# A change to a kernel

A Trainium2 kernel in raw Bass. Each change is traced through the code before it is run; then its result is given, and at the end why.

## The inputs

From the reference program:

~~~python
D_MODEL = 1024
BATCH = 1
SEQ = 128
DEPTH = 2
DEC_BATCH = 1
DEC_SEQ = 256
PAST_LEN = 128
GRID_W = 64
N_HEADS = 4
DK = D_MODEL // 8
DV = D_MODEL // 4
DK_TOT = N_HEADS * DK
DV_TOT = N_HEADS * DV
GATE_RANK = 16
GATE_TAU = 16.0
CHUNK = 64
N_GLA = (DEPTH + 1) // 2
N_MLSTM = DEPTH // 2
GLA_IN = 2 * DK_TOT + 2 * DV_TOT + 2 * GATE_RANK
MLSTM_IN = 2 * DK_TOT + 2 * DV_TOT + 4 * N_HEADS
N_GROUPS = 4
EXPERTS_PER_GROUP = 8
N_EXPERTS = N_GROUPS * EXPERTS_PER_GROUP
D_EXPERT = D_MODEL // 4
TOP_K_IN_GROUP = 2
DN_ALPHA = (2.0 * DEPTH) ** 0.25
DN_BETA = (8.0 * DEPTH) ** -0.25
LN_EPS = 1e-5
kernel_name = "hybrid_gla_mlstm_hmoe_diffusion_step"
F32 = jnp.float32
~~~

The reference program's inputs, by name, type and shape:

~~~text
x_prompt: float32 [1, 128, 1024]
x_sample: float32 [1, 256, 1024]
state_gla_S: float32 [1, 1, 2, 4, 128, 256]
state_mlstm_C: float32 [1, 1, 2, 4, 128, 256]
state_mlstm_n: float32 [1, 1, 2, 4, 128]
state_mlstm_m: float32 [1, 1, 2, 4]
c: float32 [1, 1024]
c_ctx: float32 [1024]
gla_w_in: float32 [1, 1024, 3104]
gla_w_gate: float32 [1, 2, 16, 512]
gla_b_gate: float32 [1, 2, 512]
gla_norm_g: float32 [1, 1024]
gla_w_out: float32 [1, 1024, 1024]
mlstm_w_in: float32 [1, 1024, 3088]
mlstm_b_gates: float32 [1, 4, 4]
mlstm_norm_g: float32 [1, 1024]
mlstm_w_out: float32 [1, 1024, 1024]
adaln_w: float32 [2, 1024, 6144]
adaln_b: float32 [2, 6144]
ln_g: float32 [2, 2, 1024]
ln_b: float32 [2, 2, 1024]
moe_w_group: float32 [2, 1024, 4]
moe_b_group: float32 [2, 4]
moe_w_expert: float32 [2, 1024, 32]
moe_b_expert: float32 [2, 32]
moe_w_gate: float32 [2, 32, 1024, 256]
moe_w_up: float32 [2, 32, 1024, 256]
moe_w_down: float32 [2, 32, 256, 1024]
~~~

## The kernel

This version passes the check below. Parts that the changes do not touch are left out, as marked.

~~~python
from contextlib import ExitStack
import numpy as np
import concourse.bass as bass
from concourse import mybir
F32 = mybir.dt.float32
BF16 = mybir.dt.bfloat16
I32 = mybir.dt.int32
ALU = mybir.AluOpType
ACT = mybir.ActivationFunctionType
AX = mybir.AxisListType.X
P = 128
D = 1024
KD = D // P
DEPTH = 2
N_CTX, N_LAT = 128, 256
N = N_CTX + N_LAT
NT = N // P
GRID_W = 64
H = 4
DK, DV = 128, 256
MV = DV // P
RANK = 16
TAU = 16.0
CH = 64
NCH = N // CH
NGRP, EPG = 4, 8
NE = NGRP * EPG
DE = 256
FE = DE // P
EPS = 1e-5
ALPHA = (2.0 * DEPTH) ** 0.25
CAP = 64
NS = 2 * N
NSP = NS + CAP
MAXJ = N // CAP - 1
MAXL = (NS - 1) // CAP
SC = NS // P
G = 2
PIECE = 2048
NPAIR = NE // G
FAR = NE * CAP
BLOCKS = N // CAP
CT = 4
MODN = PIECE // CT
MROUNDS = 6 * D // PIECE
BIG = 3.0e38
SMALL_W = 4 * DEPTH * KD + 2 * KD + KD // 2 * (N_LAT // GRID_W + GRID_W) + KD * 2 * RANK + 2 * H + DEPTH * KD * (NGRP + NE)
TINY_W = 2 + 4 + DEPTH * (NGRP + NE)
STREAMS = ((0, 0, N_CTX), (1, N_CTX, N))
G_OUT = 2
PIECES = [("mod", 0, i) for i in range(12)] + [("in", 0, 0, j) for j in range(3)]
# ... lines 52 to 59 left out
PIECES += [("mod", 1, i) for i in range(18, 24)]
N_EARLY = len(PIECES)
PIECES += [("exp", 0, e, j) for e in range(NE) for j in range(3)]
PIECES += [("in", 1, h, j) for h in range(H) for j in range(3)]
PIECES += [("out", 1, q, j) for q in range(G_OUT) for j in range(3)]
PIECES += [("exp", 1, e, j) for e in range(NE) for j in range(3)]
AT = {what: divmod(n, 3) for n, what in enumerate(PIECES)}
EXP_AT = [AT["exp", l, 0, 0][0] for l in range(DEPTH)]
assert all(AT["exp", l, 0, 0][1] == 0 and EXP_AT[l] % G == 0 for l in range(DEPTH))
MOD_BANK = {(0, 0): 2, (0, 1): 3, (0, 2): 4, (1, 0): 4, (1, 1): 4, (1, 2): 4}
AFTER = ((0, 3), (1, 0), (1, 3))
OUT_K = (4, 2, 2)
PIECE_OF = (0, 0, 0, 0, 1, 1, 2, 2)
OUT_BANK = (6, 7, 2, 3, 5, 7)
HALF = D // 2
N_STATES = 10
FILL = (((), (3,), (5,), (6, 7)), (2, 4))
CHAIN = {(1, 0): (2, 3, 4, 5), (1, 1): (5, 4, 3, 2), (0, 0): (0, 1), (0, 1): (1, 0)}
def chain_steps(dirs):
    out = []
    for s in range(4):
        for lat, d in CHAIN:
            if d in dirs and s < len(CHAIN[lat, d]):
                out.append((lat, d, s, CHAIN[lat, d][s], (not lat) or s < 3))
    return out
def state_places(l):
    past, out = {}, []
    for lat, d, s, n, more in chain_steps((0, 1)):
        if more:
            key = (6 + n % 2, 0)
            out.append((key, past.get(key)))
            past[key] = len(out) - 1
    return out
def is_neg(v):
    return isinstance(v, int) and v < 0
def backbone_step(nc, A, O):
    ctx = ExitStack()
    with ctx:
        def sb(name, shape, dt=F32):
            return ctx.enter_context(nc.sbuf_tensor(name, shape, dt))
        def sem(name):
            return ctx.enter_context(nc.semaphore(name))
        bank = [ctx.enter_context(nc.psum_tensor(f"bank{i}", [P, 512], F32)) for i in range(8)]
        ring = sb("ring", [P, G, 3, PIECE])
        small = sb("small", [P, SMALL_W])
        tiny = sb("tiny", [H, TINY_W])
        small_at, tiny_at = [0], [0]
        def packed(tile, at, parts, *dims):
            size = int(np.prod(dims))
            v = tile[0:parts, at[0]:at[0] + size]
            at[0] += size
            if len(dims) == 2:
                v = v.rearrange("p (a b) -> p a b", a=dims[0])
            if len(dims) == 3:
                v = v.rearrange("p (a b c) -> p a b c", a=dims[0], b=dims[1])
            return v
# ... lines 116 to 155 left out
        eidx = sb("eidx", [MAXL, MAXJ, NE])
        colq = sb("colq", [P, NPAIR])
        colw = sb("colw", [P, 1])
        e64 = sb("e64", [P, NE])
        rank_f = sb("rank_f", [MAXL, 1])
        ROWS = 2 * 2 * D
        REGION = 19372 + D + ROWS
# ... lines 163 to 181 left out
        slot_i = early[:, 0:NS].bitcast(I32)
        post = early[:, 2 * NS:2 * NS + 3 * HALF].rearrange("p (a b) -> p a b", a=3)
        qT = part("mix", 2, N)
        kT = part("mix", 2, N)
# ... lines 186 to 200 left out
        def heads(e, y):
            v = e.rearrange("p (d h) n -> p d h n", d=2)
            return v[:, :, 0:1, :] if y == 0 else v[:, :, 1:H, :]
# ... lines 204 to 233 left out
        ctmp = part("moe", N)
        sg = part("moe", DE)
        hid = part("moe", DE)
        hidT = part("moe", FE, G * CAP)
        xs = part("moe", KD, G * CAP)
        lgt = part("moe", NT, NGRP + NE)
        R = {n: sb("r_" + n, [P, NT]) for n in ("gmax", "gpm", "gsum", "gw", "m1", "m2", "pm", "dd", "den", "s1", "s2")}
# ... lines 241 to 252 left out
        prod = part("moe", NT, NE)
        early_i = early[:, NS:NS + NPAIR + NE].bitcast(I32)
        mb = sb("mb", [P, NT, NE], BF16)
        cnt = sb("cnt", [P, NE])
# ... lines 257 to 267 left out
        xlisti = sb("xlisti", [1, 2 * MAXL + 1], I32)
        S = {n: sem(n) for n in (
            "small_in", "c_in", "x_in", "state_in", "consts", "sc_zero", "silu_c", "mod_sb", "mod_cols", "mod_ready", "h_ready",
            "bias_in", "gate_st", "xtok_in", "post_in", "rows_in", "z_acc", "ln_var", "ln_std", "ln_coef", "hat_a", "hat_d", "turn_a", "turn_d",
            "ht_a", "ht_d", "x_new", "y_a", "y_d",
            "pj_ready", "pj_free", "gates_in", "logit_sb", "gate_sp", "gate_d", "e_ready",
            "scaled", "am_sum", "kt_ready", "kt_sb", "sc_ready", "am_ready", "num_ready", "ds_ready",
            "state_ready", "hvar", "hstd", "hcoef", "hnorm", "og_ready", "rd_ready", "num_cp",
            "fin_state",
            "rt_ready", "list_col", "list_row", "gexp_in", "gexp", "assign", "ranks", "slots", "lists", "diag_ready", "xg_ready", "qrow_ready",
            "cw_ready", "cw_step", "comb_done", "acc_done", "xs_ready", "gu_ready", "sg_ready", "hid_ready", "ht_ready", "ht_sb", "ya_ready", "yb_ready", "ya_sb", "yb_sb",
            "rows_ready", "rows_out", "weight_ready", "exp_in", "exp_out", "colps", "colsb", "y_out", "m_out", "fin_m",
            "dve_step", "act_step", "pool_step", "heads_done", "wgt_in", "v_ones", "wgate_in")}
        spread_in = [sem(f"spread_in{b}") for b in range(2)]
        out_state = [sem(f"out_state{b}") for b in range(2)]
        used = [sem(f"used{j}") for j in range(3)]
        landed = [[sem(f"landed{u}_{j}") for j in range(3)] for u in range(G)]
        X = [{n: sem(f"x{n}{l}") for n in ("l0", "l1", "l2", "xs", "u0", "gu", "sg", "hid", "ht", "hts", "ya", "yb", "yas", "ybs", "cw", "ws", "cb")} for l in range(DEPTH)]
        SMALL = [(small[:, :], A["small"]), (tiny[:, :], A["tiny"])]
        N_SMALL = 16 * len(SMALL)
        N_CONST = 19
        PJ_HEAD = 2 + NT
        PJ_FRONT = [1 + 2 * H, 1]
        N_PJ_L0 = PJ_FRONT[0] + H * (PJ_HEAD + MV) + 2 * NT + 2 * KD + 4
        PJ_END, PJ_QK = [], []
        for l in range(DEPTH):
            n = l * N_PJ_L0 + PJ_FRONT[l]
            PJ_END.append([n + (h + 1) * PJ_HEAD + max(h - 1, 0) * MV for h in range(H)])
            PJ_QK.append([PJ_END[l][h] - PJ_HEAD + 2 for h in range(H)])
        row_store = nc.dram_tensor("row_store", [H, 2, 2, N], F32).ap()
        gate_store = nc.dram_tensor("gate_store", [2 * DEPTH, 2, D], F32).ap()
        def den_at(t):
            return (t + 1) % NT
        block = ctx.enter_context(nc.Block())
        @block.sync
        def _(sp):
            sp.dma_start(cT[:, :, :], A["cT"]).then_inc(S["c_in"], 16)
            def load(what, src, width=PIECE):
                g, j = AT[what]
                if g >= G:
                    sp.wait_ge(used[j], g - G + 1)
                sp.dma_start(ring[:, g % G, j, 0:width], src).then_inc(landed[g % G][j], 16)
            for what in PIECES:
                kind, l, n = what[0:3]
                if kind == "mod":
                    load(what, A["w_mod"][l * MROUNDS * KD + n])
                    if (l, n) == (0, 5):
                        sp.dma_start(xT[:, :, :], A["xT"]).then_inc(S["x_in"], 16)
                    if (l, n) == (0, 17):
                        sp.dma_start(st0[:, :, 0:DV], A["st_gla"]).then_inc(S["state_in"], 16)
                    continue
                if kind == "in":
                    load(what, A["w_in"][(l * H + n) * 3 + what[3]])
                    continue
                if kind == "out":
                    at = sum(OUT_K[:what[3]])
                    load(what, A["w_out"][l * G_OUT + n, :, at * HALF:(at + OUT_K[what[3]]) * HALF], OUT_K[what[3]] * HALF)
                    continue
                if n > 0 or what[3] > 0:
                    continue
                g0 = EXP_AT[l]
                if l == 0:
                    sp.wait_ge(S["heads_done"], 1)
                    sp.dma_start(st0[:, :, :], A["st_ml"]).then_inc(S["state_in"], 16)
                assert g0 % G == 0
                p0 = l * NE // G
                def bring(i, u, j):
                    sp.dma_start(ring[:, u, j, :], A["w_moe"][bass.ds((l * NE + G * i + u) * 3 + j, 1)].rearrange("a p n -> p (a n)"))\
                      .then_inc(landed[u][j], 16)
                def up_weights(i):
                    for u in range(G):
                        sp.wait_ge(used[0], G * i + (g0 + u - G + 1))
                        bring(i, u, 0)
                    if isinstance(i, int) and i == 0:
                        sp.wait_ge(used[1], g0)
                    else:
                        sp.wait_ge(S["gu_ready"], i + p0)
                    for u in range(G):
                        bring(i, u, 1)
                def down_weights(i):
                    if not (isinstance(i, int) and i == 0):
                        sp.wait_ge(S["yb_ready"], i + p0)
                    for u in range(G):
                        if isinstance(i, int) and i == 0:
                            sp.wait_ge(used[2], g0 + u - G + 1)
                        bring(i, u, 2)
                up_weights(0)
                down_weights(0)
                up_weights(1)
                with sp.Fori(2, NE // G) as i:
                    up_weights(i)
                    down_weights(i - 1)
                down_weights(NE // G - 1)
                sp.wait_ge(S["lists"], l + 1)
                n_ext = sp.value_load(xlisti[0:1, 2 * MAXL:2 * MAXL + 1], min_val=0, max_val=MAXL)
                with sp.If(n_ext > 0):
                    with sp.Fori(0, n_ext) as i:
                        e = sp.value_load(xlisti[0:1, bass.ds(i, 1)], min_val=0, max_val=NE - 1)
                        for j, freed in enumerate(("u0", "gu", "yb")):
                            sp.wait_ge(X[l][freed], i + 1)
                            sp.dma_start(ring[:, 0, j, :],
                                         A["w_moe"][bass.ds((e + l * NE) * 3 + j, 1)].rearrange("a p n -> p (a n)"))\
                              .then_inc(X[l][f"l{j}"], 16)
                sp.wait_ge(used[2], g0 + NE)
            for t in range(NT):
                sp.wait_ge(S["y_a"], t + 1)
                sp.dma_start(O["y"][:, t, 0:HALF], xtok[:, t, 0:HALF]).then_inc(S["y_out"], 16)
                sp.wait_ge(S["y_d"], t + 1)
                sp.dma_start(O["y"][:, t, HALF:D], xtok[:, t, HALF:D]).then_inc(S["y_out"], 16)
            sp.wait_ge(S["y_out"], 16 * 2 * NT)
        @block.gpsimd
        def _(pool):
            steps = [0]
            def own(ins):
                steps[0] += 1
                ins.then_inc(S["pool_step"], 1)
                pool.wait_ge(S["pool_step"], steps[0])
            def bring_bias(l, r):
                pool.dma_start(biasrow, A["modbias"][l * MROUNDS + r]).then_inc(S["bias_in"], 16)
            def store_gate(l, y):
                n = l * MROUNDS + 1 + y
                pool.wait_ge(S["mod_sb"], n + 1)
                for i in range(2):
                    c = 2 * y + i
                    pool.dma_start(gate_store[2 * l + y, :, i * HALF:(i + 1) * HALF], modrow[c * P // CT:c * P // CT + 2, :])\
                        .then_inc(S["gate_st"], 16)
            def bring_rows(x):
                pool.wait_ge(S["gate_st"], 32 * (x + 1))
                pool.dma_start(gate_row[:, :, :], gate_store[x:x + 1].broadcast_to([P, 2, D])).then_inc(S["rows_in"], 16)
                pool.dma_start(ln_row[:, :, :], A["lnrows"][x:x + 1].broadcast_to([P, 2, D])).then_inc(S["rows_in"], 16)
            def affine(x):
                pool.wait_ge(S["rows_in"], 32 * (x + 1))
                for t in range(NT):
                    pool.wait_ge(S["hat_a"], x * NT + t + 1)
                    pool.wait_ge(S["hat_d"], x * NT + t + 1)
                    own(pool.tensor_tensor(xtok[:, t, :], ztok[:, t, :], ln_row[:, 0, :], ALU.mult))
                    own(pool.tensor_tensor(xtok[:, t, :], xtok[:, t, :], ln_row[:, 1, :], ALU.add))
                    pool.sem_inc(S["x_new"], 1)
            bring_bias(0, 0)
            ready = lambda ins: ins.then_inc(S["consts"], 1)
# ... lines 408 to 444 left out
            for j in range(MAXJ):
                ins = pool.memset(jcap[:, j, :], float(CAP * (j + 1)))
            ready(ins)
            for e in range(NE):
                ins = pool.memset(eidx[:, :, e:e + 1], float(e))
            ready(ins)
            col_i, e_i = early_i[:, 0:NPAIR], early_i[:, NPAIR:NPAIR + NE]
            own(pool.iota(col_i, pattern=[[G * CAP, NPAIR]], base=0, channel_multiplier=1))
            own(pool.tensor_copy(colq[:, :], col_i))
            own(pool.tensor_copy(colw[0:CAP, :], colq[0:CAP, 0:1]))
            own(pool.tensor_scalar(colw[CAP:P, :], colq[CAP:P, 0:1], float(-CAP), None, ALU.add))
            ready(pool.tensor_scalar(rank_f[:, :], colq[0:MAXL, 0:1], 1.0, None, ALU.add))
            own(pool.iota(e_i, pattern=[[CAP, NE]], base=0, channel_multiplier=0))
            ready(pool.tensor_copy(e64[:, :], e_i))
            ready(pool.memset(am[:, :, :], 0.0))
# ... lines 460 to 499 left out
            for t in range(NT):
                pool.wait_ge(S["hat_a"], 3 * NT + t + 1)
                own(pool.tensor_tensor(xtok[:, t, 0:HALF], ztok[:, t, 0:HALF], ln_row[:, 0, 0:HALF], ALU.mult))
                pool.tensor_tensor(xtok[:, t, 0:HALF], xtok[:, t, 0:HALF], ln_row[:, 1, 0:HALF], ALU.add).then_inc(S["y_a"], 1)
            pool.wait_ge(S["fin_m"], 1)
            pool.dma_start(O["new_n"], nfin[:, :]).then_inc(S["m_out"], 16)
# ... lines 506 to 510 left out
        def _(pe):
            n_pj = [0]
            def pj():
                n = n_pj[0]
                n_pj[0] += 1
                if n >= 2:
                    pe.wait_ge(S["pj_free"], n - 1)
                return bank[n % 2]
            read_pieces = []
            def mm(out, lhsT, rhs, start, stop):
                ins = pe.matmul(out, lhsT, rhs, start=start, stop=stop, skip_group_check=True)
                if read_pieces and start and not stop:
                    ins.then_inc(used[read_pieces.pop()], 1)
                return ins
            n_ds = [0]
            def piece(*what):
                gg, j = AT[what]
                pe.wait_ge(landed[gg % G][j], 16 * (gg // G + 1))
                return ring[:, gg % G, j, :]
            def mod_piece(l, i):
                r, k = divmod(i, KD)
                j = AT["mod", l, i][1]
                w = piece("mod", l, i).rearrange("p (c n) -> p c n", c=CT)
                b = bank[MOD_BANK[l, r]]
                for c in range(CT):
                    ins = pe.matmul(b[c * P // CT:(c + 1) * P // CT, :], scT[:, k, :], w[:, c, :],
                                    start=k == 0, stop=k == KD - 1, skip_group_check=True)
                    if c == 0 and read_pieces:
                        ins.then_inc(used[read_pieces.pop()], 1)
                ins.then_inc(used[j], 1)
            def mod_turn(l, r):
                pe.wait_ge(S["mod_sb"], l * MROUNDS + r + 1)
                b = bank[MOD_BANK[l, r]]
                for c in range(MODN // P):
                    ins = pe.transpose(b[:, c * P:(c + 1) * P], modrow[:, c * P:(c + 1) * P], ident[:, :])
                ins.then_inc(S["mod_cols"], 1)
# ... lines 547 to 569 left out
            def project(l, h, n):
                project_half(l, h, 2 * n)
                project_half(l, h, 2 * n + 1)
            def turn_out(l, h):
                pe.wait_ge(S["og_ready"], l * H + h + 1)
                for m in range(MV):
                    b = pj()
                    for t in range(NT):
                        ins = pe.transpose(b[:, t * P:(t + 1) * P], num[:, t, m * P:(m + 1) * P], ident[:, :])
                    ins.then_inc(S["pj_ready"], 1)
            def later_mods(h, pieces):
                for i in pieces:
                    if i % KD == 0 or i == 16:
                        pe.wait_ge(S["mod_ready"], MROUNDS + i // KD)
                    mod_piece(1, i)
# ... lines 585 to 618 left out
                def inter(d, n, src):
                    q = slice((n % 2) * CH, (n % 2 + 1) * CH)
                    t = n // 2
                    return mm(bank[2 + t // 2][q, t % 2 * DV:(t % 2 + 1) * DV], ed[:, d * H + h, n * CH:(n + 1) * CH], src[:, 0:DV], False, False)
                def fill(s):
                    for i in FILL[0][s]:
                        project_half(0, h + 1, i)
                    if s == 1 and h == 0:
                        for i in range(18, 21):
                            mod_piece(0, i)
                    if s == 1 and h in (1, 2):
                        later_mods(h, range(8 * h - 8, 8 * h - 4))
                    if s == 1 and h == 3:
                        later_mods(h, (16, 17))
# ... lines 633 to 660 left out
                def den(d, rows, t, left, right):
                    n = DV + den_at(t)
                    return mm(bank[3 + 2 * d][rows, n:n + 1], left, right[:, DV:DV + 1], False, False)
                def main(d, rows, t, left, right, start):
                    if t == NT - 1:
                        return mm(bank[3 + 2 * d][rows, 0:DV + 1], left, right, start, False)
                    return mm(bank[2 + 2 * d][rows, t * DV:(t + 1) * DV], left, right[:, 0:DV], start and t == 0, False)
# ... lines 668 to 673 left out
                def inter(d, n, src):
                    return main(d, slice((n % 2) * CH, (n % 2 + 1) * CH), n // 2, qe[:, d, n * CH:(n + 1) * CH], src, False)
                def inter_den(d, n, src):
                    if n // 2 < NT - 1:
                        den(d, slice((n % 2) * CH, (n % 2 + 1) * CH), n // 2, qe[:, d, n * CH:(n + 1) * CH], src)
                def fill(s):
                    for i in FILL[0][s]:
                        project_half(1, h + 1, i)
# ... lines 682 to 717 left out
            def out_products(l, t, y, ks):
                b = bank[OUT_BANK[2 * t + y]]
                for k in ks:
                    j = PIECE_OF[k]
                    w = piece("out", l, y, j)
                    at = k - sum(OUT_K[:j])
                    ins = mm(b[:, :], oT[:, k, t * P:(t + 1) * P], w[:, at * HALF:(at + 1) * HALF], k == 0, k == KD - 1)
                    j = AT["out", l, y, j][1]
                    if k == KD - 1:
                        ins.then_inc(S["z_acc"], 1)
                    if t == NT - 1:
                        if k in (3, 5, 7):
                            read_pieces.append(j) if k == KD - 1 else ins.then_inc(used[j], 1)
            def turn_hat(x, t):
                for y in range(2):
                    b = bank[y if x % 2 == 0 else 6 + y]
                    pe.wait_ge(S[("hat_a", "hat_d")[y]], x * NT + t + 1)
                    pe.wait_ge(S[("ht_a", "ht_d")[y]], x * NT + t)
                    for k in range(4):
                        ins = pe.transpose(b[:, k * P:(k + 1) * P], ztok[:, t, (4 * y + k) * P:(4 * y + k + 1) * P], ident[:, :])
                    ins.then_inc(S[("turn_a", "turn_d")[y]], 1)
            def logits(l, t):
                w = NGRP + NE
                c = slice(t * w, (t + 1) * w)
                mm(bank[6][:, c], ones[0:1, :], brt[0:1, l, :], True, False)
                for k in range(KD):
                    if k % 4 == 0:
                        pe.wait_ge(S[("ht_a", "ht_d")[k // 4]], 2 * l * NT + t + 1)
                    ins = mm(bank[6][:, c], hT[:, k, t * P:(t + 1) * P], wrt[:, l, k, :], False, k == KD - 1)
                if t == NT - 1:
                    ins.then_inc(S["rt_ready"], 1)
# ... lines 749 to 787 left out
            def gather(l):
# ... lines 789 to 804 left out
                                mm(b[:, 0:N], ones[:, :], diag[:, y].rearrange("p a b -> p (a b)"), True, True).then_inc(S["pj_ready"], 1)
                pe.wait_ge(S["pj_free"], n_pj[0])
            def up_half(j, sig=None, pair=range(G)):
                for k in range(j * KD // 2, (j + 1) * KD // 2):
                    for u in pair:
                        at = (k - j * KD // 2) * 2 * DE
                        ins = pe.matmul(bank[6][u * CAP:(u + 1) * CAP, :], xs[:, k, u * CAP:(u + 1) * CAP],
                                        ring[:, u, j, at:at + 2 * DE], start=k == 0, stop=k == KD - 1, skip_group_check=True)
                        if sig is not None and k == (j + 1) * KD // 2 - 1:
                            ins.then_inc(sig, 1)
                return ins
            def turn_hidden(sig):
                for f in range(FE):
                    ins = pe.transpose(bank[7][:, f * P:(f + 1) * P], hid[:, f * P:(f + 1) * P], ident[:, :])
                ins.then_inc(sig, 1)
            def down(y, sig, pair=range(G)):
                for f in range(FE):
                    for u in pair:
                        w = ring[:, u, 2, f * D + y * D // 2:f * D + (y + 1) * D // 2]
                        ins = pe.matmul(bank[7 - y][u * CAP:(u + 1) * CAP, :], hidT[:, f, u * CAP:(u + 1) * CAP], w,
                                        start=f == 0, stop=f == FE - 1, skip_group_check=True)
                ins.then_inc(sig, 1)
            def add_pair(have, n, sig):
                for y in range(2):
                    pe.wait_ge(have[y], n)
                    for t in (1, 2, 0):
                        ins = pe.matmul(bank[2 * t + y][:, :], cwp[:, t * P:(t + 1) * P], ysb[:, min(t, 1), y * HALF:(y + 1) * HALF],
                                        start=False, stop=False, skip_group_check=True)
                ins.then_inc(sig, 1)
            def add_input(l):
                pe.wait_ge(S["x_new"], NT * (2 * l + 1))
                for t in range(NT):
                    for y in range(2):
                        pe.matmul(bank[2 * t + y][:, :], alpha_i[:, :], xtok[:, t, y * HALF:(y + 1) * HALF],
                                  start=True, stop=False, skip_group_check=True)
            def extra_up(j, sig):
                for k in range(j * KD // 2, (j + 1) * KD // 2):
                    at = (k - j * KD // 2) * 2 * DE
                    for u in range(2):
                        ins = pe.matmul(bank[6][u * CAP:(u + 1) * CAP, 0:DE], xs[:, k, 0:CAP], ring[:, 0, j, at + u * DE:at + (u + 1) * DE],
                                        start=k == 0, stop=k == KD - 1, skip_group_check=True)
                ins.then_inc(sig, 1)
            def extra_down(sig):
                for f in range(FE):
                    for y in range(2):
                        w = ring[:, 0, 2, f * D + y * HALF:f * D + (y + 1) * HALF]
                        ins = pe.matmul(bank[7][y * CAP:(y + 1) * CAP, :], hidT[:, f, CAP:2 * CAP], w,
                                        start=f == 0, stop=f == FE - 1, skip_group_check=True)
                ins.then_inc(sig, 1)
            def extra_add(lat, ctx, n, sig):
                for t in (1, 2, 0):
                    if t != 2:
                        pe.wait_ge(lat if t else ctx, n)
                    for y in range(2):
                        r = slice(y * CAP, (y + 1) * CAP)
                        ins = pe.matmul(bank[2 * t + y][:, :], cwp[r, t * P:(t + 1) * P], ysb[r, min(t, 1), y * HALF:(y + 1) * HALF],
                                        start=False, stop=False, skip_group_check=True)
                ins.then_inc(sig, 1)
            def experts(l):
                g0 = EXP_AT[l]
                p0 = l * NE // G
                assert not read_pieces
                at = lambda i: i * 16 + 16 * (g0 // G + 1)
                def up_first(i):
                    pe.wait_ge(S["xs_ready"], i + (p0 + 1))
                    if isinstance(i, int) and i == 1:
                        pe.wait_ge(S["hid_ready"], p0 + 1)
                    if not isinstance(i, int):
                        pe.wait_ge(S["yb_sb"], i + (p0 - 1))
                    for u in range(G):
                        pe.wait_ge(landed[u][0], at(i))
                    up_half(0, used[0])
                def up_second(i):
                    for u in range(G):
                        pe.wait_ge(landed[u][1], at(i))
                    up_half(1).then_inc(S["gu_ready"], 1)
                def turn_step(i):
                    pe.wait_ge(S["hid_ready"], i + (p0 + 1))
                    if not (isinstance(i, int) and i == 0):
                        pe.wait_ge(S["ya_sb"], i + p0)
                    pe.sem_inc(used[1], G)
                    turn_hidden(S["ht_ready"])
                def down_step(i, last=False):
                    pe.wait_ge(S["ht_sb"], i + (p0 + 1))
                    for u in range(G):
                        pe.wait_ge(landed[u][2], at(i))
                    down(0, S["ya_ready"])
                    if not last:
                        pe.wait_ge(S["hid_ready"], i + (p0 + 2))
                    down(1, S["yb_ready"])
                def add_step(i, last=False):
                    pe.wait_ge(S["cw_ready"], i + (p0 + 1))
                    add_pair((S["ya_sb"], S["yb_sb"]), i + (p0 + 1), S["comb_done"])
                    if not last:
                        pe.sem_inc(used[2], G)
                up_first(0)
                up_second(0)
                add_input(l)
                up_first(1)
                turn_step(0)
                up_second(1)
                down_step(0)
                add_step(0)
                with pe.Fori(2, NPAIR) as i:
                    up_first(i)
                    turn_step(i - 1)
                    up_second(i)
                    down_step(i - 1)
                    add_step(i - 1)
                turn_step(NPAIR - 1)
                pe.sem_inc(X[l]["u0"], 1)
                pe.sem_inc(X[l]["gu"], 1)
                down_step(NPAIR - 1, last=True)
                add_step(NPAIR - 1, last=True)
                pe.sem_inc(X[l]["yb"], 1)
                pe.wait_ge(S["comb_done"], p0 + NPAIR)
                pe.sem_inc(X[l]["cb"], 1)
                pe.wait_ge(S["lists"], l + 1)
                n_ext = pe.value_load(xlisti[0:1, 2 * MAXL:2 * MAXL + 1], min_val=0, max_val=MAXL)
                with pe.If(n_ext > 0):
                    with pe.Fori(0, n_ext) as i:
                        pe.wait_ge(X[l]["xs"], i + 1)
                        pe.wait_ge(X[l]["l0"], i * 16 + 16)
                        extra_up(0, X[l]["u0"])
                        pe.wait_ge(X[l]["l1"], i * 16 + 16)
                        extra_up(1, X[l]["gu"])
                        pe.wait_ge(X[l]["hid"], i + 1)
                        turn_hidden(X[l]["ht"])
                        pe.wait_ge(X[l]["hts"], i + 1)
                        pe.wait_ge(X[l]["l2"], i * 16 + 16)
# ... lines 935 to 937 left out
                        pe.wait_ge(X[l]["cb"], i + 2)
                pe.sem_inc(used[2], G)
                pe.sem_inc(S["acc_done"], 1)
            pe.wait_ge(S["silu_c"], 1)
            for l in range(DEPTH):
# ... lines 943 to 991 left out
                pe.wait_ge(S["num_ready"], (l + 1) * H)
                pe.sem_inc(S["heads_done"], 1)
                out_projection(l)
                route(l)
# ... lines 996 to 1001 left out
        def _(act):
# ... lines 1003 to 1010 left out
            def own(ins):
                steps[0] += 1
                ins.then_inc(S["act_step"], 1)
                act.wait_ge(S["act_step"], steps[0])
            def pj():
                n_pj[0] += 1
                act.wait_ge(S["pj_ready"], n_pj[0])
                return bank[(n_pj[0] - 1) % 2]
            def free(ins):
                ins.then_inc(S["pj_free"], 1)
# ... lines 1021 to 1035 left out
            def open_gate(l, h):
                f(rt[:, h % 2], rt[:, h % 2], ACT.Silu if l == 0 else ACT.Sigmoid)
            def head_norm(l, h):
                n = l * H + h
                act.wait_ge(S["hvar"], n + 1)
                f(hstd[:, :], hmv[:, :, 1], ACT.Sqrt, bias=epst[:, 0:1]).then_inc(S["hstd"], 1)
                act.wait_ge(S["hcoef"], n + 1)
                for t in range(NT):
                    src = bank[2 + t // 2][:, t % 2 * DV:(t % 2 + 1) * DV] if l == 0 else num[:, t, :]
                    ins = f(num[:, t, :], src, ACT.Identity, scale=hstd[:, t:t + 1], bias=hnb[:, t:t + 1])
                ins.then_inc(S["hnorm"], 1)
            def keep_out(l, h):
                for m in range(MV):
                    k = MV * h + m
                    free(f(oT[:, k, :], pj()[:, 0:N], ACT.Copy, scale=hng[:, l, k:k + 1]))
# ... lines 1051 to 1066 left out
            def take_sums(h):
                act.wait_ge(S["rd_ready"], h + 1)
                for t in range(NT):
                    src = bank[2][:, t * DV:(t + 1) * DV] if t < 2 else bank[3][:, 0:DV]
                    n = den_at(t)
                    ins = f(num[:, t, :], src, ACT.Copy, scale=rden[:, 0, n:n + 1])
                ins.then_inc(S["num_cp"], 1)
            def bring_rows(h):
                if h >= 2:
                    act.wait_ge(S["am_ready"], 2 * H + 2 * h - 2)
                act.dma_start(spread[h % 2], row_store[h:h + 1].broadcast_to([P, 2, 2, N])).then_inc(spread_in[h % 2], 16)
# ... lines 1078 to 1107 left out
            def hat(x, t):
                act.wait_ge(S["ln_var"], x * NT + t + 1)
                f(lstd[:, t:t + 1], lmv[:, t, 1:2], ACT.Sqrt, bias=epst[:, 0:1]).then_inc(S["ln_std"], 1)
                act.wait_ge(S["ln_coef"], x * NT + t + 1)
                z = ztok[:, t, 0:HALF] if x % 2 == 0 else bank[2 * t][:, :]
                f(ztok[:, t, 0:HALF], z, ACT.Identity, scale=lstd[:, t:t + 1], bias=lnb_t[:, t:t + 1])\
                    .then_inc(S["hat_a"], 1)
            def keep_hat(x, t):
                s = 0 if t == 0 else 1
                b = bank[0 if x % 2 == 0 else 6]
                act.wait_ge(S["turn_a"], x * NT + t + 1)
                for k in range(4):
                    ins = f(hT[:, k, t * P:(t + 1) * P], b[:, k * P:(k + 1) * P], ACT.Identity, scale=cg[:, k, s:s + 1], bias=cb[:, k, s:s + 1])
                ins.then_inc(S["ht_a"], 1)
            def softplus(y):
                a, b = heads(ea, y), heads(eb, y)
                own(f(b, a, ACT.Abs))
                own(f(b, b, ACT.Exp, scale=-1.0))
                f(b, b, ACT.Ln, bias=onet[:, 0:1]).then_inc(S["gate_sp"], 1)
            def decays(y):
                a, b, c, e = (heads(v, y) for v in (ea, eb, ec, ed))
                act.wait_ge(S["gate_d"], y + 1)
                f(c, a, ACT.Exp, scale=-1.0 / TAU).then_inc(S["e_ready"], 1)
                f(b, b, ACT.Exp, scale=-1.0 / TAU).then_inc(S["e_ready"], 1)
                f(e, e, ACT.Exp, scale=1.0 / TAU).then_inc(S["e_ready"], 1)
                act.wait_ge(S["e_ready"], 4 * y + 1)
                f(a, a, ACT.Exp, scale=1.0 / TAU).then_inc(S["e_ready"], 1)
            for l in range(DEPTH):
# ... lines 1136 to 1208 left out
                def gate(i):
                    act.wait_ge(S["gu_ready"], i + (p0 + 1))
                    f(sg, bank[6][:, 0:DE], ACT.Silu).then_inc(S["sg_ready"], 1)
                def keep_hidden(i):
                    act.wait_ge(S["ht_ready"], i + (p0 + 1))
                    f(hidT.rearrange("p a b -> p (a b)"), bank[7][:, 0:FE * P], ACT.Copy).then_inc(S["ht_sb"], 1)
                gate(0)
# ... lines 1216 to 1223 left out
                with act.If(n_ext > 0):
                    with act.Fori(0, n_ext) as i:
                        act.wait_ge(X[l]["gu"], i + 2)
                        f(sg[CAP:P], bank[6][0:CAP, 0:DE], ACT.Silu).then_inc(X[l]["sg"], 1)
                        act.wait_ge(X[l]["ht"], i + 1)
                        f(hidT[:, :, CAP:P], bank[7][:, 0:FE * P].rearrange("p (a b) -> p a b", a=FE)[:, :, CAP:P], ACT.Copy).then_inc(X[l]["hts"], 1)
                if l == 0:
                    for t in range(NT):
# ... lines 1232 to 1239 left out
        def _(dve):
            steps = [0]
            def own(ins):
                steps[0] += 1
                ins.then_inc(S["dve_step"], 1)
                dve.wait_ge(S["dve_step"], steps[0])
            def behind(ins):
                steps[0] += 1
                return ins.then_inc(S["dve_step"], 1)
            def catch_up():
                dve.wait_ge(S["dve_step"], steps[0])
            def mod_rows(l, r):
                g, j = AT["mod", l, r * KD + KD - 1]
                dve.wait_ge(used[j], g + 1)
                dve.wait_ge(S["bias_in"], 16 * (l * MROUNDS + r + 1))
                if (l, r) != (0, 0):
                    dve.wait_ge(S["gate_st"], 32 * (0, 0, 1, 2, 2, 3)[l * MROUNDS + r])
                dve.tensor_tensor(modrow, bank[MOD_BANK[l, r]][:, :], biasrow, ALU.add).then_inc(S["mod_sb"], 1)
            def mod_columns(l, r):
                n = l * MROUNDS + r + 1
                dve.wait_ge(S["mod_cols"], n)
                c = slice(r * 2 * KD, (r + 1) * 2 * KD)
                got = bank[MOD_BANK[l, r]][:, :].rearrange("p (b c x) -> p c b x", b=MODN // P, c=CT)[:, :, :, 0:2]
                own(dve.tensor_copy(mod[:, l, c, :].rearrange("p (c b) s -> p c b s", c=CT), got))
                if r != 1:
                    a = (1 if r == 0 else 4) * KD
                    own(dve.tensor_scalar(mod[:, l, a:a + KD, :], mod[:, l, a:a + KD, :], 1.0, None, ALU.add))
                dve.sem_inc(S["mod_ready"], 1)
            def modulate(l, p):
                for k in range(KD):
                    for s, a, z in STREAMS:
                        ins = dve.tensor_scalar(hT[:, k, a:z], xT[:, k, a:z], mod[:, l, (p + 1) * KD + k, s:s + 1],
                                                mod[:, l, p * KD + k, s:s + 1], ALU.mult, ALU.add)
                    ins.then_inc(S["h_ready"], 1)
            def fold(x):
                l, p = AFTER[x]
                scale, shift = (mod[:, l, i * KD:(i + 1) * KD, :] for i in (p + 1, p))
                behind(dve.tensor_tensor(cg[:, :, :], scale, lng[:, x, :].unsqueeze(2).broadcast_to([P, KD, 2]), ALU.mult))
                own(dve.tensor_tensor(cb[:, :, :], scale, lnb[:, x, :].unsqueeze(2).broadcast_to([P, KD, 2]), ALU.mult))
                own(dve.tensor_tensor(cb[:, :, :], cb[:, :, :], shift, ALU.add))
# ... lines 1280 to 1294 left out
            def hat(x, t):
# ... lines 1296 to 1303 left out
                else:
                    own(dve.scalar_tensor_tensor(out=ztok[:, t, HALF:D], in0=z, scalar=lmv[:, t, 0:1],
                                                 in1=ln_row[:, 0, HALF:D], op0=ALU.subtract, op1=ALU.mult))
                    dve.scalar_tensor_tensor(out=xtok[:, t, HALF:D], in0=ztok[:, t, HALF:D], scalar=lstd[:, t:t + 1],
                                             in1=ln_row[:, 1, HALF:D], op0=ALU.mult, op1=ALU.add).then_inc(S["y_d"], 1)
            def keep_hat(x, t):
                s = 0 if t == 0 else 1
                b = bank[1 if x % 2 == 0 else 7]
                dve.wait_ge(S["turn_d"], x * NT + t + 1)
                for k in range(4):
                    ins = dve.tensor_scalar(hT[:, 4 + k, t * P:(t + 1) * P], b[:, k * P:(k + 1) * P], cg[:, 4 + k, s:s + 1],
                                            cb[:, 4 + k, s:s + 1], ALU.mult, ALU.add)
                ins.then_inc(S["ht_d"], 1)
# ... lines 1317 to 1345 left out
            def head_stats(l, h):
                n = l * H + h
                for t in range(NT):
                    src = bank[2 + t // 2][:, t % 2 * DV:(t % 2 + 1) * DV] if l == 0 else num[:, t, :]
                    behind(dve.bn_stats(hstat[:, t, :], src))
                catch_up()
                for t in range(NT):
                    ins = dve.bn_aggr(hmv[:, t, :], hstat[:, t, :])
                ins.then_inc(S["hvar"], 1)
            def head_coef(l, h):
                n = l * H + h
                dve.wait_ge(S["hstd"], n + 1)
                dve.wait_ge(S["hvar"], n + 1)
                own(dve.reciprocal(hstd[:, :], hstd[:, :]))
                dve.scalar_tensor_tensor(out=hnb[:, :], in0=hmv[:, :, 0], scalar=-1.0, in1=hstd[:, :], op0=ALU.mult, op1=ALU.mult)\
                    .then_inc(S["hcoef"], 1)
            def head_gate(l, h):
                n = l * H + h
                dve.wait_ge(S["hnorm"], n + 1)
                dve.wait_ge(S["pj_free"], PJ_END[l][h])
                dve.tensor_tensor(num[:, :, :], num[:, :, :], rt[:, h % 2, :, :], ALU.mult).then_inc(S["og_ready"], 1)
            def denominators(h, d):
                den = bank[3 + 2 * d][:, DV:DV + NT]
                r = rden[:, d, :]
                own(dve.scalar_tensor_tensor(out=r, in0=den, scalar=-1.0, in1=cols[:, 12 + d * NT:12 + (d + 1) * NT, h], op0=ALU.mult, op1=ALU.max))
                own(dve.tensor_tensor(r, r, den, ALU.max))
                own(dve.reciprocal(r, r))
                if d == 0:
                    dve.sem_inc(S["rd_ready"], 1)
            def both_directions(h):
                dve.wait_ge(S["num_cp"], h + 1)
                for t in range(NT):
                    n = den_at(t)
                    src = bank[4][:, t * DV:(t + 1) * DV] if t < 2 else bank[5][:, 0:DV]
                    behind(dve.scalar_tensor_tensor(out=num[:, t, :], in0=src, scalar=rden[:, 1, n:n + 1], in1=num[:, t, :],
                                                    op0=ALU.mult, op1=ALU.add))
                catch_up()
# ... lines 1383 to 1411 left out
            for l in range(DEPTH):
# ... lines 1413 to 1450 left out
                def scale_gla(h, parts):
                    b = h % 2
                    dve.wait_ge(S["pj_free"], PJ_QK[0][h])
                    for part in parts:
                        for d in range(2):
                            for e, src in (((eb, kT), (ec, kT)), ((ea, qT), (ed, qT)))[part]:
                                ins = dve.tensor_tensor(e[:, d * H + h, :], e[:, d * H + h, :], src[:, b, :], ALU.mult)
                    if 1 in parts:
                        ins.then_inc(S["scaled"], 1)
                def decay_ends(y):
                    dve.wait_ge(S["e_ready"], 4 * y + 4)
                    for d in range(2):
                        last = CH - 1 if d == 0 else 0
                        v = heads(ed, y)[:, d].rearrange("p a (n c) -> p a n c", c=CH)
                        behind(dve.tensor_copy(heads(dec, y)[:, d], v[:, :, :, last]))
                    catch_up()
# ... lines 1467 to 1491 left out
                        def between(s):
                            if s == 1 and h == 0:
                                decay_ends(1)
                            if s == 1 and h + 1 < H:
                                scale_gla(h + 1, (0,))
# ... lines 1497 to 1537 left out
                def first(onehot, scores, top, pm, w):
                    behind(dve.tensor_reduce(top, scores, AX, ALU.max))
                    catch_up()
                    own(dve.tensor_tensor(onehot, scores, top.unsqueeze(2).broadcast_to([P, NT, w]), ALU.is_equal))
                    own(dve.tensor_tensor(onehot, onehot, ramp[:, EPG - w:EPG].unsqueeze(1).broadcast_to([P, NT, w]), ALU.mult))
                    own(dve.tensor_reduce(pm, onehot, AX, ALU.max))
                    own(dve.tensor_tensor(onehot, onehot, pm.unsqueeze(2).broadcast_to([P, NT, w]), ALU.is_equal))
# ... lines 1545 to 1644 left out
                def take(off, u):
                    return dve.tensor_copy(xs[:, :, u * CAP:(u + 1) * CAP], xg[:, :, bass.ds(off, CAP)])
                def bring_x(i):
                    off = [dve.value_load(offi[0:1, bass.ds(i * G + u, 1)], min_val=0, max_val=NS) for u in range(G)]
                    if not (isinstance(i, int) and p0 + i == 0):
                        dve.wait_ge(S["gu_ready"], i + p0)
                    for u in range(G):
                        ins = take(off[u], u)
                    ins.then_inc(S["xs_ready"], 1)
                def keep_hidden(i):
                    dve.wait_ge(S["sg_ready"], i + (p0 + 1))
                    dve.tensor_tensor(hid, sg, bank[6][:, DE:2 * DE], ALU.mult).then_inc(S["hid_ready"], 1)
                def gated(b, y):
                    for s in (1, 0):
                        ins = dve.tensor_tensor(ysb[:, s, y * HALF:(y + 1) * HALF], b, gate_row[:, s, y * HALF:(y + 1) * HALF], ALU.mult)
                    return ins
                def keep_y(i):
                    dve.wait_ge(S["ya_ready"], i + (p0 + 1))
                    if not (isinstance(i, int) and p0 + i == 0):
                        dve.wait_ge(S["comb_done"], i + p0)
                    gated(bank[7][:, :], 0).then_inc(S["ya_sb"], 1)
                    dve.wait_ge(S["yb_ready"], i + (p0 + 1))
                    gated(bank[6][:, :], 1).then_inc(S["yb_sb"], 1)
                def weights(col, step, done):
                    dve.tensor_copy(pcol[:, :], col).then_inc(step, 1)
                    dve.wait_ge(step, done + 1)
                    dve.scalar_tensor_tensor(out=cwp, in0=qrow[:, 0, :], scalar=pcol[:, 0:1], in1=qrow[:, 2, :],
                                             op0=ALU.is_equal, op1=ALU.mult).then_inc(step, 1)
                    dve.scalar_tensor_tensor(out=ctmp, in0=qrow[:, 1, :], scalar=pcol[:, 0:1], in1=qrow[:, 3, :],
                                             op0=ALU.is_equal, op1=ALU.mult).then_inc(step, 1)
                    dve.wait_ge(step, done + 3)
                    return dve.tensor_tensor(cwp, cwp, ctmp, ALU.add)
                def pair_weights(i):
                    if not (isinstance(i, int) and p0 + i == 0):
                        dve.wait_ge(S["comb_done"], i + p0)
                    weights(colq[:, bass.ds(i, 1)], S["cw_step"], i * 3 + 3 * p0).then_inc(S["cw_ready"], 1)
                dve.wait_ge(S["xg_ready"], l + 1)
                dve.wait_ge(S["rows_in"], 32 * (2 * l + 2))
# ... lines 1683 to 1697 left out
                with dve.If(n_ext > 0):
                    with dve.Fori(0, n_ext) as i:
                        off = dve.value_load(xlisti[0:1, bass.ds(i + MAXL, 1)], min_val=0, max_val=NS)
                        dve.wait_ge(X[l]["gu"], i + 1)
                        take(off, 0).then_inc(X[l]["xs"], 1)
                        dve.wait_ge(X[l]["sg"], i + 1)
                        dve.tensor_tensor(hid[CAP:P], sg[CAP:P], bank[6][CAP:P, 0:DE], ALU.mult).then_inc(X[l]["hid"], 1)
                        dve.wait_ge(X[l]["cb"], i + 1)
                        weights(colx[:, bass.ds(i, 1)], X[l]["ws"], i * 3).then_inc(X[l]["cw"], 1)
# ... lines 1707 to 1729 left out
def kernel(x_prompt, x_sample, state_gla_S, state_mlstm_C, state_mlstm_n, state_mlstm_m, c, c_ctx,
# ... lines 1731 to 1736 left out
    def feat(a):
        a = np.asarray(a)
        a = a.reshape(a.shape[:-1] + (a.shape[-1] // P, P))
        return np.moveaxis(a, -1, 0)
    def rows(a, cols):
        a = np.asarray(a)[:, cols]
        return a.reshape(-1, P, a.shape[1]).transpose(1, 0, 2).reshape(P, -1)
    def tokens(a):
        return np.asarray(a).reshape(-1, KD, P).transpose(2, 1, 0)
# ... lines 1746 to 1760 left out
    w_moe = np.stack([
        up[:, :, 0:D // 2].reshape(DEPTH, NE, KD // 2, P, 2 * DE).transpose(0, 1, 3, 2, 4).reshape(DEPTH, NE, P, PIECE),
        up[:, :, D // 2:D].reshape(DEPTH, NE, KD // 2, P, 2 * DE).transpose(0, 1, 3, 2, 4).reshape(DEPTH, NE, P, PIECE),
        np.asarray(moe_w_down).reshape(DEPTH, NE, FE, P, D).transpose(0, 1, 3, 2, 4).reshape(DEPTH, NE, P, PIECE)], 2)
    nf = D // 4
    freqs = np.exp(-np.log(10000.0) * np.arange(nf) / nf).astype(np.float32)
    def emb(n):
        a = np.arange(n, dtype=np.float32)[:, None] * freqs
        return np.concatenate([np.sin(a), np.cos(a)], -1).reshape(n, KD // 2, P).transpose(2, 1, 0)
# ... lines 1770 to 1779 left out
    def lay(a):
        return np.asarray(a).reshape(-1, P, a.shape[-1]).transpose(1, 0, 2)
# ... lines 1782 to 1784 left out
    post = np.concatenate([lay(pr), lay(np.tile(pc, (P // GRID_W, 1)))], 1)
    st_ml = np.concatenate([np.asarray(state_mlstm_C[0, 0]), np.asarray(state_mlstm_n[0, 0])[..., None]], -1)
    ins = {
        "xT": np.concatenate([tokens(x_prompt[0]), tokens(x_sample[0])], 2),
        "cT": tokens(np.stack([np.asarray(c_ctx), np.asarray(c[0])])),
        "wgate": np.asarray(gla_w_gate[0]),
        "wgt": np.stack([rows(mlstm_w_in[0], r_[go + H * y:go + H * (y + 1)]).reshape(P, KD, H) for y in range(4)]),
        "st_gla": np.asarray(state_gla_S[0, 0]).reshape(2 * H, DK, DV).transpose(1, 0, 2),
# ... lines 1793 to 1801 left out
    ins = {n: np.ascontiguousarray(a) for n, a in ins.items()}
    A = {n: nc.dram_tensor("in_" + n, a.shape, mybir.dt.from_np(a.dtype), kind="ExternalInput").ap() for n, a in ins.items()}
    O = {n: nc.dram_tensor("out_" + n, s, F32, kind="ExternalOutput").ap() for n, s in outs.items()}
# ... lines 1805 to 1810 left out
~~~

## The check

Each version is built for the chip and then run in the instruction-level simulator with its race detector on. The run must end, and the outputs must be finite and agree with the reference within bounds. A version can fail by a data race, a semaphore race, a deadlock, NaN or inf, wrong values, a read of memory that it has not written, or a refusal by the build. The simulator fills memory that was never written with NaN and refuses most reads of bytes that still belong to an earlier tile.

## Change 1, to the kernel above

~~~diff
--- before.py
+++ after.py
@@ -72,6 +72,7 @@
 PIECE_OF = (0, 0, 0, 0, 1, 1, 2, 2)
 OUT_BANK = (6, 7, 2, 3, 5, 7)
 HALF = D // 2
+X_SLOT = (2, 1, 0)
 N_STATES = 10
 FILL = (((), (3,), (5,), (6, 7)), (2, 4))
 CHAIN = {(1, 0): (2, 3, 4, 5), (1, 1): (5, 4, 3, 2), (0, 0): (0, 1), (0, 1): (1, 0)}
@@ -357,7 +358,9 @@
                 with sp.Fori(2, NE // G) as i:
                     up_weights(i)
                     down_weights(i - 1)
-                down_weights(NE // G - 1)
+                for u in range(G):
+                    sp.wait_ge(used[0], g0 + NE - G + u + 1)
+                    sp.dma_start(ring[:, u, 0, :], A["w_moe"][(l * NE + NE - G + u) * 3 + 2]).then_inc(landed[u][2], 16)
                 sp.wait_ge(S["lists"], l + 1)
                 n_ext = sp.value_load(xlisti[0:1, 2 * MAXL:2 * MAXL + 1], min_val=0, max_val=MAXL)
                 with sp.If(n_ext > 0):
@@ -365,7 +368,7 @@
                         e = sp.value_load(xlisti[0:1, bass.ds(i, 1)], min_val=0, max_val=NE - 1)
                         for j, freed in enumerate(("u0", "gu", "yb")):
                             sp.wait_ge(X[l][freed], i + 1)
-                            sp.dma_start(ring[:, 0, j, :],
+                            sp.dma_start(ring[:, 0, X_SLOT[j], :],
                                          A["w_moe"][bass.ds((e + l * NE) * 3 + j, 1)].rearrange("a p n -> p (a n)"))\
                               .then_inc(X[l][f"l{j}"], 16)
                 sp.wait_ge(used[2], g0 + NE)
@@ -817,10 +820,10 @@
                 for f in range(FE):
                     ins = pe.transpose(bank[7][:, f * P:(f + 1) * P], hid[:, f * P:(f + 1) * P], ident[:, :])
                 ins.then_inc(sig, 1)
-            def down(y, sig, pair=range(G)):
+            def down(y, sig, slot=2, pair=range(G)):
                 for f in range(FE):
                     for u in pair:
-                        w = ring[:, u, 2, f * D + y * D // 2:f * D + (y + 1) * D // 2]
+                        w = ring[:, u, slot, f * D + y * D // 2:f * D + (y + 1) * D // 2]
                         ins = pe.matmul(bank[7 - y][u * CAP:(u + 1) * CAP, :], hidT[:, f, u * CAP:(u + 1) * CAP], w,
                                         start=f == 0, stop=f == FE - 1, skip_group_check=True)
                 ins.then_inc(sig, 1)
@@ -841,13 +844,13 @@
                 for k in range(j * KD // 2, (j + 1) * KD // 2):
                     at = (k - j * KD // 2) * 2 * DE
                     for u in range(2):
-                        ins = pe.matmul(bank[6][u * CAP:(u + 1) * CAP, 0:DE], xs[:, k, 0:CAP], ring[:, 0, j, at + u * DE:at + (u + 1) * DE],
+                        ins = pe.matmul(bank[6][u * CAP:(u + 1) * CAP, 0:DE], xs[:, k, 0:CAP], ring[:, 0, X_SLOT[j], at + u * DE:at + (u + 1) * DE],
                                         start=k == 0, stop=k == KD - 1, skip_group_check=True)
                 ins.then_inc(sig, 1)
             def extra_down(sig):
                 for f in range(FE):
                     for y in range(2):
-                        w = ring[:, 0, 2, f * D + y * HALF:f * D + (y + 1) * HALF]
+                        w = ring[:, 0, X_SLOT[2], f * D + y * HALF:f * D + (y + 1) * HALF]
                         ins = pe.matmul(bank[7][y * CAP:(y + 1) * CAP, :], hidT[:, f, CAP:2 * CAP], w,
                                         start=f == 0, stop=f == FE - 1, skip_group_check=True)
                 ins.then_inc(sig, 1)
@@ -888,10 +891,10 @@
                     pe.wait_ge(S["ht_sb"], i + (p0 + 1))
                     for u in range(G):
                         pe.wait_ge(landed[u][2], at(i))
-                    down(0, S["ya_ready"])
+                    down(0, S["ya_ready"], 0 if last else 2)
                     if not last:
                         pe.wait_ge(S["hid_ready"], i + (p0 + 2))
-                    down(1, S["yb_ready"])
+                    down(1, S["yb_ready"], 0 if last else 2)
                 def add_step(i, last=False):
                     pe.wait_ge(S["cw_ready"], i + (p0 + 1))
                     add_pair((S["ya_sb"], S["yb_sb"]), i + (p0 + 1), S["comb_done"])
@@ -911,8 +914,9 @@
                     up_second(i)
                     down_step(i - 1)
                     add_step(i - 1)
+                pe.wait_ge(S["yb_ready"], p0 + NPAIR - 1)
+                pe.sem_inc(X[l]["u0"], 1)
                 turn_step(NPAIR - 1)
-                pe.sem_inc(X[l]["u0"], 1)
                 pe.sem_inc(X[l]["gu"], 1)
                 down_step(NPAIR - 1, last=True)
                 add_step(NPAIR - 1, last=True)
~~~

### Trace

1. The hunks, in the diff's order.
 - Hunk 1 adds `X_SLOT = (2, 1, 0)`.
 - Hunk 2 (sync engine) replaces `down_weights(NE // G - 1)`. The last pair's down weights now go to ring slot 0, after `used[0]`, and signal `landed[u][2]`.
 - Hunk 3 (sync engine) sends the extra experts' piece j to ring slot `X_SLOT[j]`.
 - Hunk 4 gives `down` a `slot` argument for its ring reads.
 - Hunk 5 makes `extra_up` and `extra_down` read `X_SLOT[...]`.
 - Hunk 6 makes `down_step` pass slot 0 when `last`.
 - Hunk 7 (PE) adds a wait on `yb_ready` and moves the `X[l]["u0"]` increment ahead of `turn_step(NPAIR - 1)`.

2. Shapes and names. G = 2, NE = 32, NPAIR = 16. The new source is `A["w_moe"][(l * NE + NE - G + u) * 3 + 2]`. For l = 0 that is rows 92 and 95, and for l = 1 rows 188 and 191, inside DEPTH*NE*3 = 192. An integer index leaves [P, 2048], matching `ring[:, u, 0, :]`. The old form used j = 2 of experts 30 and 31, which are the same rows. `X_SLOT` is global and defined before use. The calls `down(0, S["ya_ready"], 0 if last else 2)` bind `slot` positionally, and no printed caller passes `pair` there. This closes.

3. Is slot 0 free when the new DMA overwrites it? PE runs `up_half(0, used[0])`, which adds 1 per u on the matmul of k = 3. After pair i the count is g0 + 2(i+1). At i = 2 it reaches g0+6, at i = 14 g0+30, and at i = 15 g0+31 (u = 0), then g0+32 (u = 1). The new waits ask `g0 + NE - G + u + 1`, which is g0+31 for u = 0 and g0+32 for u = 1. Each is the increment attached to the last slot 0 read by that u. The Trainium skill's TensorE page says matmuls complete in program order, so no earlier slot 0 read is pending. The data side closes.

4. Can the new wait deadlock? The sync engine has already issued `up_weights(15)` and `down_weights(14)` in trip i = 15. PE's `up_first(15)` needs `xs_ready`, `yb_sb` at 14 + p0, and `landed[u][0]`. None needs the new DMA. No cycle appears.

5. Extra-expert slots. Slot 2 now takes j = 0, freed by `u0`. The first `u0` increment follows `pe.wait_ge(S["yb_ready"], p0 + NPAIR - 1)`. That count of 15 in this layer comes from `down(1)` of pair 14, the last reader of slot 2. Slot 1 keeps `gu`, after `turn_step(15)`, whose `hid_ready` wait covers the second up half. Slot 0 takes j = 2 and waits `yb`, incremented after the last `add_step`, whose `yb_sb` wait follows `down(1)` of pair 15. In later trips `extra_up(0)` reads slot 2 and signals `u0`, and `extra_up(1)` reads slot 1 and signals `gu`. The extra-down call lies in left-out lines, but its function reads slot 0, matching the loader. The mapping is consistent.

6. Next layer's pieces. After the extras, `sp.wait_ge(used[2], g0 + NE)` requires the final `pe.sem_inc(used[2], G)`. Pairs 0..14 give 30 and the last gives 32. That increment follows all pair and extra work, so `("in", 1, ...)` loads into slot 0 come after the down weights there are read. This one is sound.

7. The remaining question is the count on `landed[u][2]`, which the last two pairs' down DMAs share. Before the change `down_weights(i)` held `sp.wait_ge(S["yb_ready"], i + p0)`. For i = 15 this meant pair 14's `down` had run, so PE had already passed its wait on `landed[u][2]` for pair 14. That wait disappears with the removed call. What replaces it?
 - Sync engine, trip i = 15: `up_weights(15)`, then `down_weights(14)` waits `yb_ready >= 14 + p0` and starts the slot 2 DMAs on `landed[0][2]` and `landed[1][2]`.
 - Immediately after, it waits `used[0] >= g0+31`, then starts the slot 0 DMA on `landed[0][2]`. It then waits g0+32 and starts the one on `landed[1][2]`.
 - PE, trip i = 15: `up_first(15)` reaches g0+31 and g0+32. Then come `turn_step(14)`, `up_second(15)` and only then `down_step(14)` with `pe.wait_ge(landed[u][2], at(14))`.

 So both `used[0]` counts are reached before PE makes the wait for pair 14. With B = 16*(g0//G), at(14) = B+240 and at(15) = B+256. Before pair 14's DMA the semaphore stands at B+224.

8. Does anything else order the landing of pair 14's DMA before the issue of pair 15's? `up_first(15)` waits on `landed[u][0]` and `up_second(15)` on `landed[u][1]`; neither is index 2. `yb_ready >= 14 + p0` shows pair 13 consumed, not pair 14 landed. Both DMAs are on the sync queue, but the DMA page of the Trainium skill says completion is not FIFO per issuing engine. It also says that with two DMAs in flight on one semaphore the later one's early engine completions can fill the count. With 16 increments from each, B+240 can be met by, say, 12 from pair 14 and 4 from pair 15. The suspicion stands: the wait at at(14) can be met by different increments.

9. Compared with the earlier pairs: at i = 2, `down_weights(1)` waits `yb_ready >= 1 + p0`, after PE's wait at(0). At the middle trip i = 8, `down_weights(7)` waits 7 + p0, after at(6). `landed[u][0]` and `landed[u][1]` have the same protection through `used[0]` and `gu_ready`. Only the new last load lacks it. The wait at(15) itself needs both DMAs complete and is sound.

10. Consequence. If the mixed count passes early, `down(0)` of pair 14 reads slot 2 while its DMA is still writing, so a data race on the ring follows from the same fault. The cause is the semaphore: an increment to `landed[u][2]` not ordered with the outstanding wait. This structure exists on every schedule, in layer 0 already, whether or not the timing happens to give good values. Slots, shapes, extras and the layer handover are clean. The forecast is that the race detector reports a semaphore race on `landed[0][2]` or `landed[1][2]`, with a ring data race as the less likely label.

Verdict before the run: it fails with a semaphore race (chance of passing: 10 in 100).

### Result

The version failed with a semaphore race.

~~~text
SemaphoreRace: PE (I-2033) waits for semaphore $205 landed0_2 >= 416, which can be met by SP (I-258) (incremented it to 416) and also by SP (I-273) (incremented it to 432): on hardware the wait may pass after either.
~~~

## Trying a fix

Step 7 found this: 416 is at(14) with B = 176, PE's wait for pair 14, and 432 is pair 15's load. SP must issue that load after the wait; `ya_ready` at p0 + NPAIR - 1 proves it passed for both u, earlier than the removed `yb_ready` wait.

~~~diff
--- before.py
+++ after.py
@@ -359,4 +359,5 @@
                     up_weights(i)
                     down_weights(i - 1)
+                sp.wait_ge(S["ya_ready"], p0 + NPAIR - 1)
                 for u in range(G):
                     sp.wait_ge(used[0], g0 + NE - G + u + 1)
~~~

Pair 14's `down(0)` comes after both waits on `landed[u][2]`, so its `ya_ready` increment orders both new increments behind them in each layer. Nothing before that increment needs pair 15's down weights, so no cycle forms, and the later `ya_ready` increment follows on PE. Counts and slots are unchanged, and the load need not wait for `down(1)`. The remaining risk is a second fault in the remapped extra slots, whose code is partly left out; it looks small. Chance of passing: 90 in 100.

The patched version passed the check.

The run reported no race in the simulator; the patched version was not run on a chip. The patch cures the fault. It gives up the overlap of the last down load with `turn_step(14)`, `up_second(15)` and `down(0)` of pair 14, which a PE signal placed right after the two `landed[u][2]` waits would partly restore. The slot remapping was not tested alone.

## Why change 1 failed

The deciding rule is in the Trainium skill's DMA page: with two DMAs in flight on one semaphore, the later one's increments can fill the count before the earlier has landed, and completion is not FIFO per issuing engine. Before the change, the `yb_ready` wait in `down_weights` protected the last load. A chip could let `down(0)` of pair 14 read slot 2 before its weights have landed, so the result there could be wrong too (not run).

The trace in hindsight. The forecast was right. Step 7 decided it by setting the lost `yb_ready` wait against PE's order in trip 15, and step 8 ruled out other ordering. Steps 5 and 6 rest partly on left-out lines in the extra-expert loop, and step 5 says so for the extra-down call. The slot remapping that they cleared stays in the patched version, which passed. The ring data race of step 10 was not reported; it is likely the same fault's consequence, and in the patched version the `ya_ready` wait removes it, since pair 15's increments can no longer fill PE's count for pair 14.

To carry over. When a load is moved earlier by replacing its buffer-free wait, check that the new load is issued after the consumer has passed its wait for the previous load on the same completion semaphore, or after that previous load has fully landed, because a free buffer alone may show neither.
